# A change to a kernel

A Trainium2 kernel in Tile for eight cores. Each change is traced through the code before it is run; then its result is given, and at the end why.

## The inputs

From the reference program:

~~~python
D_MODEL = 1024
BATCH = 1
SEQ = 256
DEPTH = 2
GRID_W = 64
MIX_W = D_MODEL
EPS = 1e-6
D_RNN = MIX_W
RNN_BLOCKS = 4
RNN_BW = D_RNN // RNN_BLOCKS
CONV_A_W = 4
CONV_A_LEFT = 2
LRU_C = 8.0
N_HEADS = 8
N_KV = 2
HEAD_DIM = MIX_W // N_HEADS
GROUP = N_HEADS // N_KV
ROPE_THETA = 10000.0
Q_BLOCK = 128
D_CONV = MIX_W
CONV_C_W = 3
CONV_C_LEFT = 1
N_BRANCH = 3
IN_SIZES = (D_RNN, D_RNN,
            N_HEADS * HEAD_DIM, N_KV * HEAD_DIM, N_KV * HEAD_DIM, N_HEADS * HEAD_DIM,
            D_CONV, D_CONV, D_CONV, D_CONV,
            N_BRANCH * D_MODEL)
N_IN = sum(IN_SIZES)
kernel_name = "hybrid_rglru_gqa_shortconv_encoder"
_drawn_inputs = setup_float32
def setup_float32(seed: int = 0) -> dict:
    key = jax.random.key(0)
    ks = jax.random.split(key, 20)
    f32 = jnp.float32
    nrm = lambda k, shp, s: jax.random.normal(k, shp, f32) * s
    a8 = jax.random.uniform(ks[12], (DEPTH, 2, D_RNN), f32, minval=0.9, maxval=0.999)
    a = a8 ** (1.0 / LRU_C)
    lam = jnp.log(a) - jnp.log1p(-a)
    return {
        "x": nrm(ks[0], (BATCH, SEQ, D_MODEL), 1.0),
        "c": nrm(ks[1], (BATCH, D_MODEL), 1.0),
        "w_ada": nrm(ks[2], (DEPTH, D_MODEL, 3 * D_MODEL), 0.5 * D_MODEL ** -0.5),
        "b_ada": nrm(ks[3], (DEPTH, 3 * D_MODEL), 0.01),
        "norm_g": 1.0 + nrm(ks[4], (DEPTH, D_MODEL), 0.02),
        "w_in": nrm(ks[5], (DEPTH, D_MODEL, N_IN), D_MODEL ** -0.5),
        "conv_a_w": nrm(ks[6], (DEPTH, CONV_A_W, D_RNN), CONV_A_W ** -0.5),
        "conv_a_b": nrm(ks[7], (DEPTH, D_RNN), 0.01),
        "w_rg": nrm(ks[8], (DEPTH, 2, RNN_BLOCKS, RNN_BW, RNN_BW), RNN_BW ** -0.5),
        "b_rg": nrm(ks[9], (DEPTH, 2, D_RNN), 0.01),
        "w_ig": nrm(ks[10], (DEPTH, 2, RNN_BLOCKS, RNN_BW, RNN_BW), RNN_BW ** -0.5),
        "b_ig": nrm(ks[11], (DEPTH, 2, D_RNN), 0.01),
        "lru_lam": lam,
        "q_norm_g": 1.0 + nrm(ks[13], (DEPTH, HEAD_DIM), 0.02),
        "k_norm_g": 1.0 + nrm(ks[14], (DEPTH, HEAD_DIM), 0.02),
        "conv_c_w": nrm(ks[15], (DEPTH, CONV_C_W, D_CONV), CONV_C_W ** -0.5),
        "w_branch": nrm(ks[16], (DEPTH, N_BRANCH, MIX_W, D_MODEL), MIX_W ** -0.5),
        "w_out": nrm(ks[17], (DEPTH, D_MODEL, D_MODEL), D_MODEL ** -0.5),
    }
def setup_float32(seed=0):
    import zlib
    import numpy as np
    out = dict(_drawn_inputs(seed))
    spreads = {}
    factors = {'conv_a_b': 3.445, 'b_rg': 51.629, 'b_ig': 8.0, 'q_norm_g': 8.0, 'k_norm_g': 8.0}
    for name, (base, spread) in spreads.items():
        noise = np.random.default_rng([zlib.crc32(name.encode()), seed]).standard_normal(out[name].shape)
        drawn = base * np.exp(spread * noise) if base else spread * noise
        out[name] = __import__('jax').numpy.asarray(drawn.astype(out[name].dtype))
    for name, factor in factors.items():
        out[name] = (out[name] * factor).astype(out[name].dtype)
    return out
def setup_inputs():
    return {k: jnp.asarray(v).astype(jnp.bfloat16) for k, v in setup_float32(0).items()}
~~~

## The kernel

This version passes the check below.

~~~python
import numpy as np
from concourse import mybir
import concourse.bass as bass
BF = mybir.dt.bfloat16
F32 = mybir.dt.float32
ALU = mybir.AluOpType
AF = mybir.ActivationFunctionType
AX = mybir.AxisListType
S, D, L = 256, 1024, 2
EPS = 1e-6
ALL8 = ("core_a", "core_b", "hbm")
GROUPS = [list(range(8))]
OFF = {"xa": 0, "ga": 1024, "q": 2048, "k": 3072, "v": 3328, "gb": 3584, "xc": 4608,
       "bc": 5632, "cc": 6656, "gc": 7680, "m0": 8704, "m1": 9728, "m2": 10752}
def input_shard_spec():
    return {
        "w_ada": (None, None, ALL8),
        "b_ada": (None, ALL8),
        "conv_a_w": (None, None, ("core_a", "core_b")),
        "conv_a_b": (None, ("core_a", "core_b")),
        "w_rg": (None, None, ("core_a", "core_b"), None, "hbm"),
        "w_ig": (None, None, ("core_a", "core_b"), None, "hbm"),
        "b_rg": (None, None, ALL8),
        "b_ig": (None, None, ALL8),
        "lru_lam": (None, None, ALL8),
        "conv_c_w": (None, None, ALL8),
        "w_branch": (None, None, None, ALL8),
        "w_out": (None, None, ALL8),
    }
def rope_tables():
    half = 64
    inv = 10000.0 ** (-np.arange(0, half, 2, dtype=np.float32) / half)
    s = np.arange(S)
    ar = (s // 64).astype(np.float32)[:, None] * inv
    ac = (s % 64).astype(np.float32)[:, None] * inv
    cos = np.concatenate([np.cos(ar), np.cos(ar), np.cos(ac), np.cos(ac)], axis=1)
    sin = np.concatenate([np.sin(ar), -np.sin(ar), np.sin(ac), -np.sin(ac)], axis=1)
    return np.stack([cos, sin]).astype(np.float32)
PA = {"bada": (0, 6), "ng": (6, 16)}
PB = {}
_n = 0
for _nm, _c in (("caw", 16), ("cab", 4), ("brg", 4), ("big", 4), ("lam", 4), ("ccw", 6)):
    PB[_nm] = (_n, _c)
    _n += _c
NPA, NPB = 22, _n
DEPTH = 2
def ins_of(i):
    return getattr(i, "ins", i)
def kernel(tc, ins, outs):
    nc = tc.nc
    out = outs[0]
    from contextlib import ExitStack
    with ExitStack() as es:
        P = es.enter_context(tc.sbuf_pool(name="persist", bufs=1))
        W = es.enter_context(tc.sbuf_pool(name="work", bufs=1))
        W2 = es.enter_context(tc.sbuf_pool(name="work2", bufs=2))
        PM = es.enter_context(tc.psum_pool(name="pmm", bufs=8))
        pid_sp = nc.sync.partition_id()
        pid_dve = nc.vector.partition_id()
        pid_pool = nc.gpsimd.partition_id()
        def bank(nm, dt=F32):
            return PM.tile([128, 512 if dt == F32 else 1024], dt, name=nm, tag="mm")
        def rsqrt(y, x, shape):
            I32 = mybir.dt.int32
            t = W2.tile(shape, F32, name="nt%d" % shape[1])
            nc.vector.tensor_scalar(y.bitcast(I32), x.bitcast(I32), -0.5, float(0x5F3759DF), ALU.mult, ALU.add)
            for _ in range(2):
                nc.vector.tensor_tensor(t[:], y, y, ALU.mult)
                nc.vector.scalar_tensor_tensor(t[:], t[:], -0.5, x, ALU.mult, ALU.mult)
                nc.vector.scalar_tensor_tensor(y, t[:], 1.5, y, ALU.add, ALU.mult)
        xn = P.tile([128, 2, 1024], BF, name="xn")
        nc.scalar.dma_start(out=xn[:], in_=ins["x"][0].rearrange("(b p) d -> p b d", p=128))
        ct = P.tile([128, 8], BF, name="ct")
        nc.sync.dma_start(out=ct[:], in_=ins["c"][0].rearrange("(p k) -> p k", k=8))
        ident_d = nc.inline_tensor(np.eye(128, dtype=np.float32), name="ident_f")
        ident_f = P.tile([128, 128], F32, name="ident_f_sb")
        nc.sync.dma_start(out=ident_f[:], in_=ident_d[:])
        wada = []
        for l in range(L):
            wada.append(P.tile([128, 8, 384], BF, name=f"wada{l}"))
        for h in range(2):
            nc.sync.dma_start(out=wada[0][:, 4 * h:4 * h + 4], in_=ins["w_ada"][0].rearrange("(p k) c -> p k c", k=8)[:, 4 * h:4 * h + 4])
        prow = {0: P.tile([NPA, 128], BF, name="prowA"), 1: P.tile([NPB, 128], BF, name="prowB")}
        def prl(nm, ap, eng=None):
            g, T = (0, PA) if nm in PA else (1, PB)
            o, c = T[nm]
            (eng or nc.sync).dma_start(out=prow[g][o:o + c, :], in_=ap)
        prl("bada", ins["b_ada"].rearrange("l (j p) -> (l j) p", p=128), nc.scalar)
        prl("ng", ins["norm_g"].rearrange("l (k p) -> (l k) p", p=128), nc.scalar)
        rope_d = nc.inline_tensor(rope_tables(), name="rope")
        rope = P.tile([128, 2, 2, 128], F32, name="rope_sb")
        gqk = P.tile([128, 2, 2, 128], BF, name="gqk")
        GRP = ("xc", "cc", "gc", "bc", "gb", "ga", "m2", "m0", "m1")
        WT = []
        wq = []
        def wload(out, in_, l):
            d = nc.sync.dma_start(out=out, in_=in_)
            wq.append(d)
            if l == 1 and len(wq) > DEPTH:
                tc.add_manual_dep(ins_of(d), ins_of(wq[-1 - DEPTH]).name, mybir.DependencyInfo(mybir.DependencyClass.Sync, mybir.DependencyReason.DATA), reason="throttle")
        for l in range(L):
            wr = ins["w_in"][l].rearrange("(k p) c -> p k c", p=128)
            w = {}
            w["xa"] = P.tile([128, 8, 256], BF, name=f"wxa{l}")
            w["qkv"] = P.tile([128, 8, 384], BF, name=f"wqkv{l}")
            for g in GRP:
                w[g] = P.tile([128, 8, 128], BF, name=f"w{g}{l}")
            w["rg"] = P.tile([128, 2, 2, 128], BF, name=f"wrg{l}")
            w["ig"] = P.tile([128, 2, 2, 128], BF, name=f"wig{l}")
            w["br"] = P.tile([128, 3, 8, 128], BF, name=f"wbr{l}")
            w["out"] = P.tile([128, 8, 128], BF, name=f"wout{l}")
            WT.append(w)
            wload(out=w["xa"][:], in_=wr[:, :, bass.ds((pid_sp // 2) * 256, 256)], l=l)
            wload(out=w["qkv"][:, :, 0:128], in_=wr[:, :, bass.ds(OFF["q"] + pid_sp * 128, 128)], l=l)
            if l == 0:
                prl("caw", ins["conv_a_w"].rearrange("l t (j p) -> (l t j) p", p=128))
                prl("cab", ins["conv_a_b"].rearrange("l (j p) -> (l j) p", p=128))
                prl("brg", ins["b_rg"].rearrange("l r p -> (l r) p"))
                prl("big", ins["b_ig"].rearrange("l r p -> (l r) p"))
                prl("lam", ins["lru_lam"].rearrange("l r p -> (l r) p"))
                prl("ccw", ins["conv_c_w"].rearrange("l t p -> (l t) p"))
            wload(out=w["qkv"][:, :, 128:256], in_=wr[:, :, bass.ds(OFF["k"] + (pid_sp // 4) * 128, 128)], l=l)
            wload(out=w["qkv"][:, :, 256:384], in_=wr[:, :, bass.ds(OFF["v"] + (pid_sp // 4) * 128, 128)], l=l)
            if l == 0:
                nc.sync.dma_start(out=rope[:], in_=rope_d[:].rearrange("t (b p) d -> p t b d", p=128))
                nc.sync.dma_start(out=gqk[:, :, 0], in_=ins["q_norm_g"][:, :].partition_broadcast(128))
                nc.sync.dma_start(out=gqk[:, :, 1], in_=ins["k_norm_g"][:, :].partition_broadcast(128))
            for r in range(2):
                wload(out=w["rg"][:, r], in_=ins["w_rg"][l, r, 0].rearrange("(j p) c -> p j c", p=128), l=l)
            for r in range(2):
                wload(out=w["ig"][:, r], in_=ins["w_ig"][l, r, 0].rearrange("(j p) c -> p j c", p=128), l=l)
            for g in GRP:
                wload(out=w[g][:], in_=wr[:, :, bass.ds(OFF[g] + pid_sp * 128, 128)], l=l)
            for b in (2, 1, 0):
                wload(out=w["br"][:, b], in_=ins["w_branch"][l, b].rearrange("(p k) c -> p k c", k=8), l=l)
            wload(out=w["out"][:], in_=ins["w_out"][l].rearrange("(p k) c -> p k c", k=8), l=l)
            if l == 0:
                wload(out=wada[1][:], in_=ins["w_ada"][1].rearrange("(p k) c -> p k c", k=8), l=1)
        GB = {nm: P.tile([128, 8, S], BF, name="g_" + nm) for nm in ("yc", "ya", "yb", "mg")}
        MALL = [P.tile([128, 8, 3], F32, name=f"mall{l}") for l in range(L)]
        SG = P.tile([128, 8, 2], F32, name="sg")
        HT1 = P.tile([128, 8, S], BF, name="hT1")
        FIN = [P.tile([128, 1024], BF, name=f"fin{b}") for b in range(2)]
        cur = {}
        def open_block(bufs, n):
            cur["cm"] = tc.collective(replica_groups=GROUPS, shared_outs=[b[:] for b in bufs], sems=n)
            cur["cc"] = cur["cm"].__enter__()
        def close_block():
            cur["cm"].__exit__(None, None, None)
        def bcast(i, dst, src, pat):
            cc = cur["cc"]
            cc.remote_dma_broadcast_einops(dst[:], src, remote_sem=cc.sems[i], repeat=pat, sizes=({"b": 8} if "(a b)" in pat else None))
            cc.wait_inc(cc.sems[i], 16, acquire=[dst[:]])
            return dst
        NL = mybir.EngineType
        open_block([MALL[0], GB["yc"], GB["ya"], GB["yb"], GB["mg"], MALL[1], SG, HT1], 8)
        es1 = ExitStack()
        es1.enter_context(tc.manual_schedule(engines={NL.PE, NL.Activation, NL.DVE}))
        ident = P.tile([128, 128], BF, name="ident")
        nc.vector.tensor_copy(ident[:], ident_f[:])
        ones = P.tile([128, 128], BF, name="ones")
        nc.vector.memset(ones[:], 1.0)
        onesf = P.tile([128, 128], F32, name="onesf")
        nc.gpsimd.memset(onesf[:], 1.0)
        xap = P.tile([128, 2, S + 4], BF, name="xap")
        nc.gpsimd.memset(xap[:], 0.0)
        vcp = P.tile([128, S + 2], BF, name="vcp")
        nc.gpsimd.memset(vcp[:], 0.0)
        warm = P.tile([128, 1], F32, name="warm")
        nc.scalar.activation(warm[:], onesf[:, 0:1], AF.Tanh)
        ss = W.tile([128, 2], F32, name="ss")
        scr = W.tile([128, 2, 1024], BF, name="scr", tag="big")
        nc.scalar.activation(scr[:, 0], xn[:, 0], AF.Square, accum_out=ss[:, 0:1])
        nc.vector.scalar_tensor_tensor(scr[:, 1], xn[:, 1], 1.0, xn[:, 1], ALU.mult, ALU.mult, accum_out=ss[:, 1:2])
        def hilo_diag(rs, nm):
            hi = W.tile([128, 2], BF, name="hi" + nm)
            hif = W.tile([128, 2], F32, name="hif" + nm)
            lof = W.tile([128, 2], F32, name="lof" + nm)
            dg = W.tile([128, 2, 2, 128], BF, name="dg" + nm)
            nc.vector.tensor_copy(hi[:], rs)
            nc.vector.tensor_copy(hif[:], hi[:])
            nc.vector.tensor_tensor(lof[:], rs, hif[:], ALU.subtract)
            for b in range(2):
                nc.vector.tensor_scalar(dg[:, b, 0], ident[:], hif[:, b:b + 1], None, ALU.mult)
                nc.vector.tensor_scalar(dg[:, b, 1], ident[:], lof[:, b:b + 1], None, ALU.mult)
            return dg
        ptA = P.tile([128, NPA], F32, name="ptA")
        ppA = bank("ppA", BF)
        nc.tensor.transpose(ppA[:, 0:NPA], prow[0][:], ident[0:NPA, 0:NPA])
        nc.vector.tensor_copy(ptA[:], ppA[:, 0:NPA])
        G1, SH, HG, OWN = {}, {}, {}, {}
        def mods_a(l):
            mp = bank(f"modp{l}")
            for j in range(3):
                for k in range(8):
                    nc.tensor.matmul(mp[:, j:j + 1], lhsT=wada[l][:, k, j * 128:(j + 1) * 128], rhs=ct[:, k:k + 1],
                                     start=(k == 0), stop=(k == 7))
            ms = P.tile([128, 3], F32, name=f"mods{l}")
            nc.vector.tensor_tensor(ms[:], mp[:, 0:3], ptA[:, 3 * l:3 * l + 3], ALU.add)
            bcast(0 if l == 0 else 5, MALL[l], ms[:], "R p f -> S p R f")
        def mods_b(l):
            mf = MALL[l][:].rearrange("p r f -> p (r f)")
            g1 = P.tile([128, 8], F32, name=f"g1_{l}")
            nc.vector.scalar_tensor_tensor(g1[:], mf[:, 8:16], 1.0, ptA[:, 6 + 8 * l:14 + 8 * l], ALU.add, ALU.mult)
            hg = P.tile([128, 1], F32, name=f"hg_{l}")
            nc.vector.tensor_scalar(hg[:], mf[:, bass.ds(16 + pid_dve, 1)], 0.5, None, ALU.mult)
            own = P.tile([128, 2], F32, name=f"own_{l}")
            nc.vector.tensor_copy(own[:, 0:1], g1[:, bass.ds(pid_dve, 1)])
            nc.vector.tensor_copy(own[:, 1:2], mf[:, bass.ds(pid_dve, 1)])
            G1[l], SH[l], HG[l], OWN[l] = g1, mf[:, 0:8], hg, own
        ms_ = W.tile([128, 2], F32, name="ms_")
        nc.vector.tensor_scalar(ms_[:], ss[:], 1.0 / D, EPS, ALU.mult, ALU.add)
        rs = W.tile([128, 2], F32, name="rs")
        rsqrt(rs[:], ms_[:], [128, 2])
        mods_a(0)
        dg0 = hilo_diag(rs[:], "0")
        ptB = P.tile([128, NPB], F32, name="ptB")
        def col(nm, i):
            o, _ = PB[nm]
            return ptB[:, o + i:o + i + 1]
        hb = P.tile([128, 8], F32, name="hb")
        lc1 = P.tile([128, 4], F32, name="lc1")
        dga = [P.tile([128, 2, 4, 128], BF, name=f"dga{l}") for l in range(L)]
        dgc = [P.tile([128, 3, 128], BF, name=f"dgc{l}") for l in range(L)]
        ctab = [P.tile([128, 2, 2, 128], F32, name=f"ctab{l}") for l in range(L)]
        stab = [P.tile([128, 2, 2, 128], F32, name=f"stab{l}") for l in range(L)]
        def params_b():
            ppB = bank("ppB", BF)
            nc.tensor.transpose(ppB[:, 0:NPB], prow[1][:], ident[0:NPB, 0:NPB])
            nc.vector.tensor_copy(ptB[:], ppB[:, 0:NPB])
            o, _ = PB["brg"]
            nc.vector.tensor_scalar(hb[:], ptB[:, o:o + 8], 0.5, None, ALU.mult)
        sp = P.tile([128, 4, 4], F32, name="sp")
        def softplus_a():
            o, c = PB["lam"]
            lam = ptB[:, o:o + c]
            nc.vector.scalar_tensor_tensor(sp[:, 0, :], lam, -1.0, lam, ALU.mult, ALU.min)
            nc.vector.tensor_scalar(sp[:, 3, :], lam, -1.0, 0.0, ALU.mult, ALU.max)
            nc.scalar.activation(sp[:, 1, :], sp[:, 0, :], AF.Exp)
            nc.scalar.activation(sp[:, 2, :], sp[:, 1, :], AF.Ln, bias=1.0)
            nc.scalar.activation(warm[:], onesf[:, 0:1], AF.Tanh)
        def softplus_b():
            nc.vector.tensor_tensor(sp[:, 3, :], sp[:, 3, :], sp[:, 2, :], ALU.add)
            nc.vector.tensor_scalar(lc1[:], sp[:, 3, :], -4.0, None, ALU.mult)
        def diags(l):
            for j in range(2):
                for t in range(4):
                    nc.vector.tensor_scalar(dga[l][:, j, t], ident[:], col("caw", l * 8 + t * 2 + j), None, ALU.mult)
            for t in range(3):
                nc.vector.tensor_scalar(dgc[l][:, t], ident[:], col("ccw", l * 3 + t), None, ALU.mult)
        def tables(l):
            for b in range(2):
                for t in range(2):
                    nc.gpsimd.tensor_tensor(ctab[l][:, b, t], rope[:, 0, b], gqk[:, l, t], ALU.mult)
                    nc.gpsimd.tensor_tensor(stab[l][:, b, t], rope[:, 1, b], gqk[:, l, t], ALU.mult)
        hT = P.tile([128, 8, S], BF, name="hT0")
        tps = []
        for k2 in range(4):
            tp = bank("tpx")
            tpv = tp[:].rearrange("p (k s) -> p k s", k=2)
            tps.append(tpv)
            for kk in range(2):
                k = 2 * k2 + kk
                for b in range(2):
                    for hl in range(2):
                        nc.tensor.matmul(tpv[:, kk, b * 128:(b + 1) * 128], lhsT=xn[:, b, k * 128:(k + 1) * 128], rhs=dg0[:, b, hl],
                                         start=(hl == 0), stop=(hl == 1))
        mods_b(0)
        for k2 in range(4):
            tpv = tps[k2]
            k = 2 * k2
            nc.vector.tensor_scalar(hT[:, k], tpv[:, 0], G1[0][:, k:k + 1], SH[0][:, k:k + 1], ALU.mult, ALU.add)
            nc.scalar.activation(hT[:, k + 1], tpv[:, 1], AF.Identity, scale=G1[0][:, k + 1:k + 2], bias=SH[0][:, k + 1:k + 2])
        params_b()
        diags(0)
        tables(0)
        es1.close()
        AB = "R (a b) f -> S (R a) b f"
        isq = float(128 ** -0.5)
        xT = None
        xown = P.tile([128, 2, 128], BF, name="xown")
        nc.vector.tensor_copy(xown[:], xn[:, :, bass.ds(pid_dve * 128, 128)])
        def warm_pe(n):
            ps = bank("warmp")
            for _ in range(n):
                nc.tensor.matmul(ps[:, 0:S], lhsT=ident[:], rhs=dga[0][:, 0, 0:2].rearrange("p t c -> p (t c)"), start=True, stop=True)
        for l in range(L):
            if l == 1:
                open_block([GB["yc"], GB["ya"], GB["yb"], GB["mg"]] + FIN, 6)
            bi = 1 if l == 0 else 0
            w = WT[l]
            es2 = ExitStack()
            es2.enter_context(tc.manual_schedule(engines={NL.PE, NL.Activation, NL.DVE}))
            def proj(wt, sl=slice(0, 128), nm="pj"):
                ps = bank(nm)
                for k in range(8):
                    nc.tensor.matmul(ps[:, 0:S], lhsT=wt[:, k, sl], rhs=hT[:, k], start=(k == 0), stop=(k == 7))
                return ps[:, 0:S]
            ua = W.tile([128, 2, S], BF, name="ua")
            def conv_a(j):
                ps = bank("cvp")
                for t in range(4):
                    nc.tensor.matmul(ps[:, 0:S], lhsT=dga[l][:, j, t], rhs=xap[:, j, t:t + S], start=(t == 0), stop=(t == 3))
                return ps[:, 0:S]
            def qkv(b):
                ps = bank("qkvp")
                for k in range(8):
                    nc.tensor.matmul(ps[:, 0:384], lhsT=hT[:, k, b * 128:(b + 1) * 128], rhs=w["qkv"][:, k], start=(k == 0), stop=(k == 7))
                return ps
            rt = W.tile([128, 2, S], F32, name="rt")
            it = W.tile([128, 2, S], F32, name="it")
            def gate_mm(gi):
                ps = bank("gp")
                for r in range(2):
                    for j in range(2):
                        nc.tensor.matmul(ps[:, r * S:(r + 1) * S], lhsT=w[("rg", "ig")[gi]][:, r, j], rhs=ua[:, j], start=(j == 0), stop=(j == 1))
                return ps
            def gate_act(gi, ps):
                for r in range(2):
                    nc.scalar.activation((rt, it)[gi][:, r], ps[:, r * S:(r + 1) * S], AF.Tanh, scale=0.5,
                                         bias=hb[:, gi * 4 + l * 2 + r:gi * 4 + l * 2 + r + 1])
            a = W.tile([128, 2, S], F32, name="a")
            th = W.tile([128, 2, S], F32, name="th")
            den = W.tile([128, 2, S], F32, name="den")
            u = W.tile([128, 2, S], F32, name="u")
            hsc = W.tile([128, 2, S], F32, name="hsc")
            hs = W.tile([128, S], F32, name="hs")
            sq = W.tile([128, 4], F32, name="sq")
            vs = W.tile([128, 2, 128], BF, name="vs")
            qkr = W.tile([128, 2, 2, 128], F32, name="qkr")
            M1 = [W.tile([128, 256], F32, name=f"m1{b}") for b in range(2)]
            M2 = [W.tile([128, 256], F32, name=f"m2{b}") for b in range(2)]
            def sumsq(b, ps):
                for t in range(2):
                    scr2 = W2.tile([128, 128], BF, name="scr2")
                    nc.scalar.activation(scr2[:], ps[:, t * 128:(t + 1) * 128], AF.Square, accum_out=sq[:, 2 * t + b:2 * t + b + 1])
            def rope_mul(b, ps, which):
                m, tab = ((M1[b], ctab[l]), (M2[b], stab[l]))[which]
                nc.vector.tensor_tensor(m[:], ps[:, 0:256], tab[:, b].rearrange("p t d -> p (t d)"), ALU.mult)
            def rope_add(b):
                v4 = lambda ap: ap.rearrange("p (g o f) -> p g o f", o=2, f=32)
                nc.vector.tensor_tensor(v4(qkr[:, b].rearrange("p t d -> p (t d)")), v4(M1[b][:]), v4(M2[b][:])[:, :, ::-1], ALU.add)
            def silu_act(ps, nm):
                t = W.tile([128, S], F32, name=f"st_{nm}")
                nc.scalar.activation(t[:], ps, AF.Tanh, scale=0.5)
                return t
            def silu_mul(t, ps, nm):
                m = W.tile([128, S], F32, name=f"sm_{nm}")
                nc.vector.scalar_tensor_tensor(m[:], t[:], 1.0, ps, ALU.add, ALU.mult)
                return m
            ps = proj(w["xa"], slice(0, 128))
            nc.scalar.activation(xap[:, 0, 2:2 + S], ps, AF.Copy)
            if l == 0:
                softplus_a()
            ps = proj(w["xa"], slice(128, 256))
            nc.vector.tensor_copy(xap[:, 1, 2:2 + S], ps)
            qp0 = qkv(0)
            c0 = conv_a(0)
            c1_ = conv_a(1)
            nc.scalar.activation(ua[:, 0], c0, AF.Identity, bias=col("cab", l * 2))
            rope_mul(0, qp0, 0)
            nc.vector.tensor_scalar(ua[:, 1], c1_, col("cab", l * 2 + 1), None, ALU.add)
            qp1 = qkv(1)
            rope_mul(0, qp0, 1)
            sumsq(0, qp0)
            rope_add(0)
            if l == 0:
                softplus_b()
            gr = gate_mm(0)
            gi_ = gate_mm(1)
            gate_act(0, gr)
            rope_mul(1, qp1, 0)
            rope_mul(1, qp1, 1)
            rope_add(1)
            def lru_exp(r):
                c1 = lc1[:, l * 2 + r:l * 2 + r + 1]
                nc.scalar.activation(a[:, r], rt[:, r], AF.Exp, scale=c1, bias=c1)
                nc.scalar.activation(th[:, r], rt[:, r], AF.Tanh, scale=c1, bias=c1)
                nc.gpsimd.tensor_tensor(den[:, r], a[:, r], a[:, r], ALU.mult)
            lru_exp(0)
            sumsq(1, qp1)
            lru_exp(1)
            gate_act(1, gi_)
            rq = W.tile([128, 4], F32, name="rq")
            nc.vector.tensor_scalar(sq[:], sq[:], 1.0 / 128, EPS, ALU.mult, ALU.add)
            rsqrt(rq[:], sq[:], [128, 4])
            dk = W.tile([128, 2, 128], F32, name="dk")
            for b in range(2):
                nc.vector.tensor_scalar(dk[:, b], ident_f[:], rq[:, 2 + b:3 + b], None, ALU.mult)
            nq = W.tile([128, 2], F32, name="nq")
            nc.vector.tensor_scalar(nq[:], rq[:, 0:2], isq, None, ALU.mult)
            for r in range(2):
                nc.vector.scalar_tensor_tensor(den[:, r], den[:, r], 1.0, th[:, r], ALU.add, ALU.mult)
            uown = ua[:, bass.ds(pid_pool % 2, 1), :].rearrange("p o s -> p (o s)")
            for r in range(2):
                nc.gpsimd.tensor_tensor(u[:, r], it[:, r], uown, ALU.mult)
                nc.gpsimd.tensor_tensor(u[:, r], u[:, r], uown, ALU.add)
            xcs = W.tile([128, S], BF, name="xcs")
            bcs = W.tile([128, S], BF, name="bcs")
            ps = proj(w["xc"])
            nc.vector.tensor_copy(xcs[:], ps)
            ps = proj(w["cc"])
            nc.vector.tensor_tensor(vcp[:, 1:1 + S], ps, xcs[:], ALU.mult)
            tq = bank("tq")
            tqv = tq[:].rearrange("p (t s) -> p t s", t=2)
            for b in range(2):
                nc.tensor.transpose(tqv[:, 0, b * 128:(b + 1) * 128], qkr[:, b, 0], ident_f[:])
            gcp = proj(w["gc"])
            for b in range(2):
                nc.tensor.matmul(tqv[:, 1, b * 128:(b + 1) * 128], lhsT=qkr[:, b, 1], rhs=dk[:, b], start=True, stop=True)
            tc_ = silu_act(gcp, "c")
            qkT = W.tile([128, 2, S], F32, name="qkT")
            nc.vector.tensor_copy(qkT[:], tqv)
            nc.scalar.activation(den[:], den[:], AF.Sqrt, scale=-0.25)
            bcp = proj(w["bc"])
            nc.scalar.activation(bcs[:], bcp, AF.Copy)
            nc.scalar.activation(vs[:, 0], qp0[:, 256:384], AF.Copy)
            nc.scalar.activation(vs[:, 1], qp1[:, 256:384], AF.Copy)
            sc = bank("sc")
            scv = sc[:].rearrange("p (b s) -> p b s", b=2)
            for b in range(2):
                nc.tensor.matmul(scv[:, b], lhsT=qkT[:, 0, b * 128:(b + 1) * 128], rhs=qkT[:, 1], start=True, stop=True)
            cp = bank("ccp")
            for t in range(3):
                nc.tensor.matmul(cp[:, 0:S], lhsT=dgc[l][:, t], rhs=vcp[:, t:t + S], start=(t == 0), stop=(t == 2))
            mc = silu_mul(tc_, gcp, "c")
            gbp = proj(w["gb"])
            mx = W.tile([128, 2], F32, name="mx")
            nc.vector.tensor_reduce(mx[:], scv, AX.X, ALU.max)
            nc.vector.scalar_tensor_tensor(mx[:], mx[:], -1.0, nq[:], ALU.mult, ALU.mult)
            pe = W.tile([128, 2, S], F32, name="pe")
            pn = W.tile([128, 2, S], BF, name="pn")
            sm = W.tile([128, 2], F32, name="sm")
            for b in range(2):
                nc.scalar.activation(pe[:, b], scv[:, b], AF.Exp, scale=nq[:, b:b + 1], bias=mx[:, b:b + 1], accum_out=sm[:, b:b + 1])
            nc.vector.tensor_tensor(u[:, 0], u[:, 0], den[:, 0], ALU.mult)
            nc.vector.tensor_tensor_scan(hsc[:, 0], a[:, 0], u[:, 0], 0.0, ALU.mult, ALU.add)
            nc.vector.tensor_tensor(u[:, 1], u[:, 1], den[:, 1], ALU.mult)
            nc.vector.tensor_tensor_scan(hsc[:, 1, ::-1], a[:, 1, ::-1], u[:, 1, ::-1], 0.0, ALU.mult, ALU.add)
            nc.vector.tensor_tensor(mc[:], mc[:], bcs[:], ALU.mult)
            yc = W.tile([128, S], BF, name="yc")
            nc.vector.scalar_tensor_tensor(yc[:], cp[:, 0:S], 0.5, mc[:], ALU.mult, ALU.mult)
            yall = {}
            yall[2] = bcast(bi, GB["yc"], yc[:], AB)
            gap = proj(w["ga"])
            tb_ = silu_act(gbp, "b")
            ta_ = silu_act(gap, "a")
            nc.vector.reciprocal(sm[:], sm[:])
            for b in range(2):
                nc.vector.tensor_scalar(pn[:, b], pe[:, b], sm[:, b:b + 1], None, ALU.mult)
            tpp = bank("tpp", BF)
            tppv = tpp[:, 0:512].rearrange("p (j s) -> p j s", j=2)
            for j in range(2):
                for b in range(2):
                    nc.tensor.transpose(tppv[:, j, b * 128:(b + 1) * 128], pn[:, b, j * 128:(j + 1) * 128], ident[:])
            pT = W.tile([128, 2, S], BF, name="pT")
            nc.scalar.activation(pT[:], tppv, AF.Copy)
            nc.vector.tensor_tensor(hs[:], hsc[:, 0], hsc[:, 1], ALU.add)
            ma = silu_mul(ta_, gap, "a")
            ya = W.tile([128, S], BF, name="ya")
            nc.vector.scalar_tensor_tensor(ya[:], hs[:], 0.5, ma[:], ALU.mult, ALU.mult)
            yall[0] = bcast(bi + 1, GB["ya"], ya[:], AB)
            mt = {}
            def mgate(b):
                ps = proj(w[f"m{b}"])
                mt[b] = W.tile([128, S], F32, name=f"mt{b}")
                nc.scalar.activation(mt[b][:], ps, AF.Tanh, scale=0.5)
            mgate(2)
            op = bank("op")
            for j in range(2):
                nc.tensor.matmul(op[:, 0:S], lhsT=vs[:, j], rhs=pT[:, j], start=(j == 0), stop=(j == 1))
            mb = silu_mul(tb_, gbp, "b")
            yb = W.tile([128, S], BF, name="yb")
            nc.vector.scalar_tensor_tensor(yb[:], op[:, 0:S], 0.5, mb[:], ALU.mult, ALU.mult)
            yall[1] = bcast(bi + 2, GB["yb"], yb[:], AB)
            mgate(0)
            mgate(1)
            if l == 0:
                xT = P.tile([128, S], F32, name="xT0")
                tpo = bank("tpo", BF)
                for b in range(2):
                    nc.tensor.transpose(tpo[:, b * 128:(b + 1) * 128], xown[:, b], ident[:])
                nc.vector.tensor_copy(xT[:], tpo[:, 0:S])
            mg = W.tile([128, S], BF, name="mg")
            acc = None
            for b in (2, 0, 1):
                ps = bank("pbp")
                for k in range(8):
                    nc.tensor.matmul(ps[:, 0:S], lhsT=w["br"][:, b, k], rhs=yall[b][:, k], start=(k == 0), stop=(k == 7))
                t = W.tile([128, S], F32, name=f"pg{b}")
                nc.vector.scalar_tensor_tensor(t[:], mt[b][:], 1.0, ps[:, 0:S], ALU.add, ALU.mult)
                if acc is None:
                    acc = t
                else:
                    dst = mg if b == 1 else W.tile([128, S], F32, name="pgs")
                    nc.vector.tensor_tensor(dst[:], acc[:], t[:], ALU.add)
                    acc = dst
            mall_ = bcast(bi + 3, GB["mg"], mg[:], AB)
            if l == 0:
                mods_a(1)
                warm_pe(14)
                ps = bank("wop")
                for k in range(8):
                    nc.tensor.matmul(ps[:, 0:S], lhsT=w["out"][:, k], rhs=mall_[:, k], start=(k == 0), stop=(k == 7))
                xT1 = P.tile([128, S], F32, name="xT1")
                nc.vector.scalar_tensor_tensor(xT1[:], ps[:, 0:S], HG[l][:], xT[:], ALU.mult, ALU.add)
                xT = xT1
                sqx = W.tile([128, S], F32, name="sqx")
                nc.vector.tensor_tensor(sqx[:], xT1[:], xT1[:], ALU.mult)
                sp2 = bank("sp2")
                for b in range(2):
                    nc.tensor.matmul(sp2[:, b:b + 1], lhsT=sqx[:, b * 128:(b + 1) * 128], rhs=onesf[:, 0:1], start=True, stop=True)
                pay = W.tile([128, 2], F32, name="pay")
                nc.vector.tensor_copy(pay[:], sp2[:, 0:2])
                sg = bcast(6, SG, pay[:], "R p f -> S p R f")
                mods_b(1)
                warm_pe(24)
                ssr = W.tile([128, 2], F32, name="ssr")
                nc.vector.tensor_reduce(ssr[:], sg[:].rearrange("p r b -> p b r"), AX.X, ALU.add)
                ms1 = W.tile([128, 2], F32, name="ms1")
                nc.vector.tensor_scalar(ms1[:], ssr[:], 1.0 / D, EPS, ALU.mult, ALU.add)
                rs1 = W.tile([128, 2], F32, name="rs1")
                rsqrt(rs1[:], ms1[:], [128, 2])
                rp = bank("rp")
                dr = W.tile([128, 2, 128], F32, name="dr")
                for b in range(2):
                    nc.vector.tensor_scalar(dr[:, b], ident_f[:], rs1[:, b:b + 1], None, ALU.mult)
                    nc.tensor.matmul(rp[:, b * 128:(b + 1) * 128], lhsT=onesf[:], rhs=dr[:, b], start=True, stop=True)
                xg1 = W.tile([128, S], F32, name="xg1")
                nc.vector.tensor_tensor(xg1[:], xT1[:], rp[:, 0:S], ALU.mult)
                hown = W.tile([128, S], BF, name="hown")
                nc.vector.tensor_scalar(hown[:], xg1[:], OWN[1][:, 0:1], OWN[1][:, 1:2], ALU.mult, ALU.add)
                hT = bcast(7, HT1, hown[:], "R p f -> S p R f")
                tables(1)
                diags(1)
                x1n = P.tile([128, S], F32, name="x1n")
                tpo = bank("tpo1")
                for b in range(2):
                    nc.tensor.transpose(tpo[:, b * 128:(b + 1) * 128], xT[:, b * 128:(b + 1) * 128], ident_f[:])
                nc.vector.tensor_copy(x1n[:], tpo[:, 0:S])
                dh = W.tile([128, 128], F32, name="dh")
                nc.vector.tensor_scalar(dh[:], ident_f[:], HG[1][:], None, ALU.mult)
                hgp = bank("hgp")
                nc.tensor.matmul(hgp[:, 0:128], lhsT=onesf[:], rhs=dh[:], start=True, stop=True)
                hgB = P.tile([128, 128], F32, name="hgB")
                nc.vector.tensor_copy(hgB[:], hgp[:, 0:128])
                warm_pe(16)
                close_block()
            else:
                warm_pe(14)
                xf = W.tile([128, 2, 128], F32, name="xf")
                xo = W.tile([128, 2, 128], BF, name="xo")
                for b in range(2):
                    ps = bank("wop")
                    for k in range(8):
                        nc.tensor.matmul(ps[:, b * 128:(b + 1) * 128], lhsT=mall_[:, k, b * 128:(b + 1) * 128], rhs=w["out"][:, k], start=(k == 0), stop=(k == 7))
                    nc.vector.tensor_tensor(xf[:, b], ps[:, b * 128:(b + 1) * 128], hgB[:], ALU.mult)
                    nc.vector.tensor_tensor(xo[:, b], xf[:, b], x1n[:, b * 128:(b + 1) * 128], ALU.add)
                    bcast(4 + b, FIN[b], xo[:, b], "R p d -> S p (R d)")
                    nc.sync.dma_start(out=out[0, b * 128:(b + 1) * 128], in_=FIN[b][:])
                close_block()
            es2.close()
~~~

## The check

Each version is built for the chip and then run in the instruction-level simulator with its race detector on. The run must end, and the outputs must be finite and agree with the reference within bounds. A version can fail by a data race, a semaphore race, a deadlock, NaN or inf, wrong values, a read of memory that it has not written, or a refusal by the build. The simulator fills memory that was never written with NaN and refuses most reads of bytes that still belong to an earlier tile. Tile gives a tile its slot at its first write; tiles of one tag take their slots in the order in which the code first writes them, while other ready work may be reordered; a deadlock over slots is found when the kernel is built. The race detector takes semaphore waits and drains, with what follows from them, as order. Queue order serves between TensorE's matmuls and transposes, except in the row-tile case below; on another engine it does not order a compute instruction's write after an earlier compute instruction's read, whatever the distance. It also counts as data races, when nothing orders them, two engines on one PSUM bank and 32-partition quadrant, reads included; two matmuls from different row tiles of one tiling mode into one bank and quadrant; and two Pool instructions in which different Q7 cores both read or both write the same 16 partitions, the cores being counted from each operand's start partition. A wait on an engine's compute instruction covers its earlier compute instructions. Most reads of SBUF or PSUM bytes last written under another tensor's name are refused, padding included.

## Change 1, to the kernel above

~~~diff
--- before.py
+++ after.py
@@ -43,7 +43,6 @@
     PB[_nm] = (_n, _c)
     _n += _c
 NPA, NPB = 22, _n
-DEPTH = 2
 def ins_of(i):
     return getattr(i, "ins", i)
 def kernel(tc, ins, outs):
@@ -56,7 +55,6 @@
         W2 = es.enter_context(tc.sbuf_pool(name="work2", bufs=2))
         PM = es.enter_context(tc.psum_pool(name="pmm", bufs=8))
         pid_sp = nc.sync.partition_id()
-        pid_dve = nc.vector.partition_id()
         pid_pool = nc.gpsimd.partition_id()
         def bank(nm, dt=F32):
             return PM.tile([128, 512 if dt == F32 else 1024], dt, name=nm, tag="mm")
@@ -92,12 +90,15 @@
         gqk = P.tile([128, 2, 2, 128], BF, name="gqk")
         GRP = ("xc", "cc", "gc", "bc", "gb", "ga", "m2", "m0", "m1")
         WT = []
-        wq = []
-        def wload(out, in_, l):
+        gated = []
+        def wload(out, in_, l, after=None):
             d = nc.sync.dma_start(out=out, in_=in_)
-            wq.append(d)
-            if l == 1 and len(wq) > DEPTH:
-                tc.add_manual_dep(ins_of(d), ins_of(wq[-1 - DEPTH]).name, mybir.DependencyInfo(mybir.DependencyClass.Sync, mybir.DependencyReason.DATA), reason="throttle")
+            if after is not None and l == 1:
+                gated.append((d, after))
+        def release(name, ins):
+            for d, after in gated:
+                if after == name:
+                    tc.add_manual_dep(ins_of(d), ins_of(ins).name, mybir.DependencyInfo(mybir.DependencyClass.Sync, mybir.DependencyReason.DATA), reason="exchange first")
         for l in range(L):
             wr = ins["w_in"][l].rearrange("(k p) c -> p k c", p=128)
             w = {}
@@ -110,8 +111,8 @@
             w["br"] = P.tile([128, 3, 8, 128], BF, name=f"wbr{l}")
             w["out"] = P.tile([128, 8, 128], BF, name=f"wout{l}")
             WT.append(w)
-            wload(out=w["xa"][:], in_=wr[:, :, bass.ds((pid_sp // 2) * 256, 256)], l=l)
-            wload(out=w["qkv"][:, :, 0:128], in_=wr[:, :, bass.ds(OFF["q"] + pid_sp * 128, 128)], l=l)
+            wload(out=w["xa"][:], in_=wr[:, :, bass.ds((pid_sp // 2) * 256, 256)], l=l, after="yb")
+            wload(out=w["qkv"][:, :, 0:128], in_=wr[:, :, bass.ds(OFF["q"] + pid_sp * 128, 128)], l=l, after="yb")
             if l == 0:
                 prl("caw", ins["conv_a_w"].rearrange("l t (j p) -> (l t j) p", p=128))
                 prl("cab", ins["conv_a_b"].rearrange("l (j p) -> (l j) p", p=128))
@@ -119,23 +120,23 @@
                 prl("big", ins["b_ig"].rearrange("l r p -> (l r) p"))
                 prl("lam", ins["lru_lam"].rearrange("l r p -> (l r) p"))
                 prl("ccw", ins["conv_c_w"].rearrange("l t p -> (l t) p"))
-            wload(out=w["qkv"][:, :, 128:256], in_=wr[:, :, bass.ds(OFF["k"] + (pid_sp // 4) * 128, 128)], l=l)
-            wload(out=w["qkv"][:, :, 256:384], in_=wr[:, :, bass.ds(OFF["v"] + (pid_sp // 4) * 128, 128)], l=l)
+            wload(out=w["qkv"][:, :, 128:256], in_=wr[:, :, bass.ds(OFF["k"] + (pid_sp // 4) * 128, 128)], l=l, after="mg")
+            wload(out=w["qkv"][:, :, 256:384], in_=wr[:, :, bass.ds(OFF["v"] + (pid_sp // 4) * 128, 128)], l=l, after="mg")
             if l == 0:
                 nc.sync.dma_start(out=rope[:], in_=rope_d[:].rearrange("t (b p) d -> p t b d", p=128))
                 nc.sync.dma_start(out=gqk[:, :, 0], in_=ins["q_norm_g"][:, :].partition_broadcast(128))
                 nc.sync.dma_start(out=gqk[:, :, 1], in_=ins["k_norm_g"][:, :].partition_broadcast(128))
             for r in range(2):
-                wload(out=w["rg"][:, r], in_=ins["w_rg"][l, r, 0].rearrange("(j p) c -> p j c", p=128), l=l)
+                wload(out=w["rg"][:, r], in_=ins["w_rg"][l, r, 0].rearrange("(j p) c -> p j c", p=128), l=l, after="sg")
             for r in range(2):
-                wload(out=w["ig"][:, r], in_=ins["w_ig"][l, r, 0].rearrange("(j p) c -> p j c", p=128), l=l)
+                wload(out=w["ig"][:, r], in_=ins["w_ig"][l, r, 0].rearrange("(j p) c -> p j c", p=128), l=l, after="sg")
             for g in GRP:
-                wload(out=w[g][:], in_=wr[:, :, bass.ds(OFF[g] + pid_sp * 128, 128)], l=l)
-            for b in (2, 1, 0):
-                wload(out=w["br"][:, b], in_=ins["w_branch"][l, b].rearrange("(p k) c -> p k c", k=8), l=l)
-            wload(out=w["out"][:], in_=ins["w_out"][l].rearrange("(p k) c -> p k c", k=8), l=l)
-            if l == 0:
-                wload(out=wada[1][:], in_=ins["w_ada"][1].rearrange("(p k) c -> p k c", k=8), l=1)
+                wload(out=w[g][:], in_=wr[:, :, bass.ds(OFF[g] + pid_sp * 128, 128)], l=l, after="sg" if g in ("xc", "cc") else "hT")
+            for b in (2, 0, 1):
+                wload(out=w["br"][:, b], in_=ins["w_branch"][l, b].rearrange("(p k) c -> p k c", k=8), l=l, after="hT")
+                if l == 0 and b == 2:
+                    wload(out=wada[1][:], in_=ins["w_ada"][1].rearrange("(p k) c -> p k c", k=8), l=0)
+            wload(out=w["out"][:], in_=ins["w_out"][l].rearrange("(p k) c -> p k c", k=8), l=l, after="hT")
         GB = {nm: P.tile([128, 8, S], BF, name="g_" + nm) for nm in ("yc", "ya", "yb", "mg")}
         MALL = [P.tile([128, 8, 3], F32, name=f"mall{l}") for l in range(L)]
         SG = P.tile([128, 8, 2], F32, name="sg")
@@ -156,6 +157,7 @@
         open_block([MALL[0], GB["yc"], GB["ya"], GB["yb"], GB["mg"], MALL[1], SG, HT1], 8)
         es1 = ExitStack()
         es1.enter_context(tc.manual_schedule(engines={NL.PE, NL.Activation, NL.DVE}))
+        pid_dve = nc.vector.partition_id()
         ident = P.tile([128, 128], BF, name="ident")
         nc.vector.tensor_copy(ident[:], ident_f[:])
         ones = P.tile([128, 128], BF, name="ones")
@@ -238,7 +240,6 @@
             nc.vector.tensor_scalar(sp[:, 3, :], lam, -1.0, 0.0, ALU.mult, ALU.max)
             nc.scalar.activation(sp[:, 1, :], sp[:, 0, :], AF.Exp)
             nc.scalar.activation(sp[:, 2, :], sp[:, 1, :], AF.Ln, bias=1.0)
-            nc.scalar.activation(warm[:], onesf[:, 0:1], AF.Tanh)
         def softplus_b():
             nc.vector.tensor_tensor(sp[:, 3, :], sp[:, 3, :], sp[:, 2, :], ALU.add)
             nc.vector.tensor_scalar(lc1[:], sp[:, 3, :], -4.0, None, ALU.mult)
@@ -366,56 +367,59 @@
             rope_add(0)
             if l == 0:
                 softplus_b()
+                nc.scalar.activation(warm[:], onesf[:, 0:1], AF.Tanh)
             gr = gate_mm(0)
             gi_ = gate_mm(1)
             gate_act(0, gr)
             rope_mul(1, qp1, 0)
             rope_mul(1, qp1, 1)
             rope_add(1)
+            nc.vector.tensor_copy(vs[:, 0], qp0[:, 256:384])
+            nc.vector.tensor_copy(vs[:, 1], qp1[:, 256:384])
             def lru_exp(r):
                 c1 = lc1[:, l * 2 + r:l * 2 + r + 1]
                 nc.scalar.activation(a[:, r], rt[:, r], AF.Exp, scale=c1, bias=c1)
                 nc.scalar.activation(th[:, r], rt[:, r], AF.Tanh, scale=c1, bias=c1)
                 nc.gpsimd.tensor_tensor(den[:, r], a[:, r], a[:, r], ALU.mult)
+            sumsq(1, qp1)
             lru_exp(0)
-            sumsq(1, qp1)
             lru_exp(1)
             gate_act(1, gi_)
             rq = W.tile([128, 4], F32, name="rq")
-            nc.vector.tensor_scalar(sq[:], sq[:], 1.0 / 128, EPS, ALU.mult, ALU.add)
-            rsqrt(rq[:], sq[:], [128, 4])
             dk = W.tile([128, 2, 128], F32, name="dk")
-            for b in range(2):
-                nc.vector.tensor_scalar(dk[:, b], ident_f[:], rq[:, 2 + b:3 + b], None, ALU.mult)
             nq = W.tile([128, 2], F32, name="nq")
-            nc.vector.tensor_scalar(nq[:], rq[:, 0:2], isq, None, ALU.mult)
-            for r in range(2):
-                nc.vector.scalar_tensor_tensor(den[:, r], den[:, r], 1.0, th[:, r], ALU.add, ALU.mult)
+            def newton_steps():
+                nc.vector.tensor_scalar(sq[:], sq[:], 1.0 / 128, EPS, ALU.mult, ALU.add)
+                rsqrt(rq[:], sq[:], [128, 4])
+                for b in range(2):
+                    nc.vector.tensor_scalar(dk[:, b], ident_f[:], rq[:, 2 + b:3 + b], None, ALU.mult)
+                nc.vector.tensor_scalar(nq[:], rq[:, 0:2], isq, None, ALU.mult)
             uown = ua[:, bass.ds(pid_pool % 2, 1), :].rearrange("p o s -> p (o s)")
             for r in range(2):
                 nc.gpsimd.tensor_tensor(u[:, r], it[:, r], uown, ALU.mult)
                 nc.gpsimd.tensor_tensor(u[:, r], u[:, r], uown, ALU.add)
             xcs = W.tile([128, S], BF, name="xcs")
             bcs = W.tile([128, S], BF, name="bcs")
-            ps = proj(w["xc"])
-            nc.vector.tensor_copy(xcs[:], ps)
-            ps = proj(w["cc"])
-            nc.vector.tensor_tensor(vcp[:, 1:1 + S], ps, xcs[:], ALU.mult)
-            tq = bank("tq")
-            tqv = tq[:].rearrange("p (t s) -> p t s", t=2)
-            for b in range(2):
-                nc.tensor.transpose(tqv[:, 0, b * 128:(b + 1) * 128], qkr[:, b, 0], ident_f[:])
+            qkT = W.tile([128, 2, S], F32, name="qkT")
+            xcp = proj(w["xc"])
+            tq = [bank("tq"), bank("tk")]
+            for b in range(2):
+                nc.tensor.transpose(tq[0][:, b * 128:(b + 1) * 128], qkr[:, b, 0], ident_f[:])
+            ccp = proj(w["cc"])
             gcp = proj(w["gc"])
-            for b in range(2):
-                nc.tensor.matmul(tqv[:, 1, b * 128:(b + 1) * 128], lhsT=qkr[:, b, 1], rhs=dk[:, b], start=True, stop=True)
             tc_ = silu_act(gcp, "c")
-            qkT = W.tile([128, 2, S], F32, name="qkT")
-            nc.vector.tensor_copy(qkT[:], tqv)
+            nc.vector.tensor_copy(xcs[:], xcp)
+            nc.vector.tensor_tensor(vcp[:, 1:1 + S], ccp, xcs[:], ALU.mult)
+            newton_steps()
+            nc.vector.tensor_copy(qkT[:, 0], tq[0][:, 0:S])
+            for r in range(2):
+                nc.vector.scalar_tensor_tensor(den[:, r], den[:, r], 1.0, th[:, r], ALU.add, ALU.mult)
+            for b in range(2):
+                nc.tensor.matmul(tq[1][:, b * 128:(b + 1) * 128], lhsT=qkr[:, b, 1], rhs=dk[:, b], start=True, stop=True)
+            bcp = proj(w["bc"])
             nc.scalar.activation(den[:], den[:], AF.Sqrt, scale=-0.25)
-            bcp = proj(w["bc"])
-            nc.scalar.activation(bcs[:], bcp, AF.Copy)
-            nc.scalar.activation(vs[:, 0], qp0[:, 256:384], AF.Copy)
-            nc.scalar.activation(vs[:, 1], qp1[:, 256:384], AF.Copy)
+            nc.scalar.activation(warm[:], onesf[:, 0:1], AF.Tanh)
+            nc.vector.tensor_copy(qkT[:, 1], tq[1][:, 0:S])
             sc = bank("sc")
             scv = sc[:].rearrange("p (b s) -> p b s", b=2)
             for b in range(2):
@@ -423,8 +427,9 @@
             cp = bank("ccp")
             for t in range(3):
                 nc.tensor.matmul(cp[:, 0:S], lhsT=dgc[l][:, t], rhs=vcp[:, t:t + S], start=(t == 0), stop=(t == 2))
+            gbp = proj(w["gb"])
+            gap = proj(w["ga"])
             mc = silu_mul(tc_, gcp, "c")
-            gbp = proj(w["gb"])
             mx = W.tile([128, 2], F32, name="mx")
             nc.vector.tensor_reduce(mx[:], scv, AX.X, ALU.max)
             nc.vector.scalar_tensor_tensor(mx[:], mx[:], -1.0, nq[:], ALU.mult, ALU.mult)
@@ -433,6 +438,9 @@
             sm = W.tile([128, 2], F32, name="sm")
             for b in range(2):
                 nc.scalar.activation(pe[:, b], scv[:, b], AF.Exp, scale=nq[:, b:b + 1], bias=mx[:, b:b + 1], accum_out=sm[:, b:b + 1])
+            nc.scalar.activation(bcs[:], bcp, AF.Copy)
+            tb_ = silu_act(gbp, "b")
+            ta_ = silu_act(gap, "a")
             nc.vector.tensor_tensor(u[:, 0], u[:, 0], den[:, 0], ALU.mult)
             nc.vector.tensor_tensor_scan(hsc[:, 0], a[:, 0], u[:, 0], 0.0, ALU.mult, ALU.add)
             nc.vector.tensor_tensor(u[:, 1], u[:, 1], den[:, 1], ALU.mult)
@@ -442,9 +450,6 @@
             nc.vector.scalar_tensor_tensor(yc[:], cp[:, 0:S], 0.5, mc[:], ALU.mult, ALU.mult)
             yall = {}
             yall[2] = bcast(bi, GB["yc"], yc[:], AB)
-            gap = proj(w["ga"])
-            tb_ = silu_act(gbp, "b")
-            ta_ = silu_act(gap, "a")
             nc.vector.reciprocal(sm[:], sm[:])
             for b in range(2):
                 nc.vector.tensor_scalar(pn[:, b], pe[:, b], sm[:, b:b + 1], None, ALU.mult)
@@ -471,7 +476,9 @@
                 nc.tensor.matmul(op[:, 0:S], lhsT=vs[:, j], rhs=pT[:, j], start=(j == 0), stop=(j == 1))
             mb = silu_mul(tb_, gbp, "b")
             yb = W.tile([128, S], BF, name="yb")
-            nc.vector.scalar_tensor_tensor(yb[:], op[:, 0:S], 0.5, mb[:], ALU.mult, ALU.mult)
+            yb_i = nc.vector.scalar_tensor_tensor(yb[:], op[:, 0:S], 0.5, mb[:], ALU.mult, ALU.mult)
+            if l == 0:
+                release("yb", yb_i)
             yall[1] = bcast(bi + 2, GB["yb"], yb[:], AB)
             mgate(0)
             mgate(1)
@@ -493,8 +500,10 @@
                     acc = t
                 else:
                     dst = mg if b == 1 else W.tile([128, S], F32, name="pgs")
-                    nc.vector.tensor_tensor(dst[:], acc[:], t[:], ALU.add)
+                    mg_i = nc.vector.tensor_tensor(dst[:], acc[:], t[:], ALU.add)
                     acc = dst
+            if l == 0:
+                release("mg", mg_i)
             mall_ = bcast(bi + 3, GB["mg"], mg[:], AB)
             if l == 0:
                 mods_a(1)
@@ -511,7 +520,7 @@
                 for b in range(2):
                     nc.tensor.matmul(sp2[:, b:b + 1], lhsT=sqx[:, b * 128:(b + 1) * 128], rhs=onesf[:, 0:1], start=True, stop=True)
                 pay = W.tile([128, 2], F32, name="pay")
-                nc.vector.tensor_copy(pay[:], sp2[:, 0:2])
+                release("sg", nc.vector.tensor_copy(pay[:], sp2[:, 0:2]))
                 sg = bcast(6, SG, pay[:], "R p f -> S p R f")
                 mods_b(1)
                 warm_pe(24)
@@ -529,7 +538,7 @@
                 xg1 = W.tile([128, S], F32, name="xg1")
                 nc.vector.tensor_tensor(xg1[:], xT1[:], rp[:, 0:S], ALU.mult)
                 hown = W.tile([128, S], BF, name="hown")
-                nc.vector.tensor_scalar(hown[:], xg1[:], OWN[1][:, 0:1], OWN[1][:, 1:2], ALU.mult, ALU.add)
+                release("hT", nc.vector.tensor_scalar(hown[:], xg1[:], OWN[1][:, 0:1], OWN[1][:, 1:2], ALU.mult, ALU.add))
                 hT = bcast(7, HT1, hown[:], "R p f -> S p R f")
                 tables(1)
                 diags(1)
~~~

### Trace

1. Hunks, in order.
 - `DEPTH` goes. `pid_dve` moves inside the first manual region.
 - `wload` drops the depth throttle. It records `(d, after)` for l == 1, and `release` later adds a Sync edge from each recorded load to one DVE instruction.
 - The `br` load order becomes 2, 0, 1. `wada[1]` is loaded right after `br` 2 of layer 0.
 - The `warm` Tanh moves after `softplus_b`.
 - The `vs` copies move from ACT to DVE. `sumsq(1)` goes before `lru_exp(0)`.
 - The Newton work becomes a function called later. `tq` becomes two banks, and `qkT` is copied in halves.
 - A second `warm` Tanh follows the Sqrt. `gb` and `ga` are projected earlier. `bcs`, `tb_` and `ta_` follow the exponentials.
 - `yb_i`, `mg_i`, the `pay` copy and the `hown` op become release points.

2. Names. `DEPTH` was read only in the old `wload`, which is gone. `wq` has no reader left. `pid_dve` is next read in `mods_b`, first called as `mods_b(0)` after the assignment, then by `xown` and `mods_b(1)`. The parameter `ins` of `release` shadows the inputs only inside that function. `ins_of(ins).name` unwraps as the old code unwrapped DMA results. `mg_i` is set for b = 0 and b = 1, because b = 2 takes the `acc is None` branch. After the loop it is therefore the add that writes `mg`.

3. Can the gated loads form a cycle? A load of layer 1 now waits for a DVE instruction traced later. The question is whether any release instruction needs a gated byte.
 - "yb" gates `wxa1` and the q part of `wqkv1`. Layer 0 reads only `WT[0]`.
 - "mg" gates the k and v parts of `wqkv1`. `mg_i` needs `w["br"]` of layer 0, which is ungated because of `l == 1` in the condition.
 - "sg" gates `wrg1`, `wig1`, `wxc1` and `wcc1`. `pay` needs `xT1`, hence `w["out"]` of layer 0 and `HG[0]`.
 - "hT" gates the other groups, `br` and `out` of layer 1. `hown` needs `OWN[1]`, from `mods_b(1)`, from `MALL[1]`, from `mods_a(1)`, from `wada[1]`.
 The last is the dangerous one. Its load is called with `l=0` and no `after`, so it is never put in `gated`. `tables(1)` and `diags(1)` read `gqk`, `rope` and `ptB`, all loaded ungated. The graph is acyclic.

4. Could SP's in-order queue close a cycle all the same? SP is not in `engines={NL.PE, NL.Activation, NL.DVE}`, so its loads are placed by readiness. A gated load becomes ready only once its DVE instruction is scheduled, and the ungated `wada[1]` need not sit behind it. Across cores every release point needs only broadcasts issued earlier: `pay` needs the peers' `mg`, and `hown` their `sg`. Those sends need no gated layer-1 weights. Whether `add_manual_dep` accepts an edge to a later-traced instruction, across the opening of the collective, is not in the printed lines. The call takes a name and the edge is drawn in the pass pipeline, which does not require trace order.

5. Are the weights still ordered before their reads? The PE reads of layer 1 keep their tracked dependencies on the DMAs that write the tiles. Removing the throttle removes only an edge between loads. Each weight tile has its own name in a bufs=1 pool, so no load overwrites another's slot. `br` slices are indexed by `b`, so the new order changes no address.

6. PSUM slots, 8 of tag "mm". First writes per layer: pj, pj, qp0, cv0, cv1, qp1, gr, gi (8 live at most), then xc, tq, cc, gc, tk, bc, sc, cp, gb, ga, tpp, m2, op.
 - xc takes the first pj, freed by the ACT copy. tq takes the second, freed by the DVE copy.
 - cc and gc take the conv banks, freed by the two `ua` writes.
 - At tk, `dk` must exist. DVE has then passed the `vs` copies (qp0 and qp1 free once both sumsq have run), `xcs` and `vcp` (xc and cc free). None of these needs tk.
 - At ga the live banks are gc until `mc`, bc until `bcs`, sc until the exponentials, cp until `yc`, then gb and ga: six. tk is freed by `qkT[:, 1]` before the sc matmuls can run.
 - tpp follows `pn`, which needs `sm`, so sc is free. At op the live ones are gb, ga (freed by `ma`, traced before it), m2 and tpp: room remains.
 The `tk` tile is requested before cc and gc but written after them; the slot comes at first write, so this does no harm.

7. Engine orders. ACT: `sumsq(0)`, warm, `gate_act(0)`, `sumsq(1)`, `lru_exp(0)`, `lru_exp(1)`, `gate_act(1)`, `tc_`, Sqrt, warm, two Exp, `bcs`, `tb_`, `ta_`, `pT`. DVE: `vs`, `xcs`, `vcp`, Newton, `qkT[:, 0]`, den, `qkT[:, 1]`, mc, mx, u and scans, `mc*bcs`, `yc`. Does any of these precede its producer in the text? Sqrt follows both den updates. `qkT[:, 1]` follows the tk matmuls, which follow `dk`. The final `mc` product follows `bcs`. Every producer is textually earlier, so the in-order streams agree with one common order and do not deadlock over data.

8. Values on the moved reads. `newton_steps` reads all of `sq`: columns 0 and 2 from `sumsq(0)`, 1 and 3 from `sumsq(1)`, both earlier. The matmuls into `tq[1]` write columns 0:256 with start=True and the copy reads exactly `0:S`. The transposes into `tq[0]` likewise fill 0:256 before its copy. `vs` is read by the `op` matmuls after both halves are written. `den` goes through gpsimd square, DVE, Sqrt, then the product with `u`, as before.

9. Bank conflicts. qp0 and qp1 are read by ACT (`sumsq`) and DVE (`rope_mul`, `vs`). gbp and gap are read by ACT Tanh and by DVE `silu_mul`. These are two engines on one bank, which the Trainium skill's PSUM page calls a collision even for reads. Each pair reads one pool tile, and Tile's same-bank tracker serializes it. Splitting tq from tk removes a bank shared by q and k work and adds no sharing.

10. Operands. The `vs` copies are PSUM to SBUF on DVE with one tensor input, allowed. `warm` reads `onesf[:, 0:1]`, set by the Pool memset, and the repeated writes of `warm` are on ACT with tracked dependencies. `vs` of layer 1 takes its slot after layer 0's `op` matmuls, far earlier in DVE's stream. No new tile beyond one PSUM bank name appears, so SBUF does not grow.

11. Weighing. No fault was found. The riskiest new access is the layer-1 weight load held behind a later DVE instruction. What keeps it from a cycle is `wload(out=wada[1][:], ..., l=0)` together with the `l == 1` test. The remaining doubt is the builder's treatment of edges to later-traced instructions, which would appear as a build-time deadlock. The forecast is a pass.

Verdict before the run: it passes the check (chance of passing: 82 in 100).

### Result

The version passed the check.

## Why change 1 passed

A near version deadlocked:

~~~text
concourse.bass_interp.DeadlockException: Deadlock detected!
Tile ccp_554 (needed by I-555, InstMatmult from kernel.py::420) is waiting for a slot of tag 'mm' of pool 'pmm' (bufs=8); all of that tag's slots are held by pj_518, pj_527, pj_540, qkvp_428, qkvp_450, sc_551, tk_515, tq_514.
If the tiles on a line above must be live at the same time, raise bufs= for their tag or give some of them another tag.
Core 0, ins I-187, InstDMACopy from kernel.py::95 deadlocked waiting for instruction I-654, InstTensorScalarPtr from kernel.py::479 to complete in instruction I-187
[cut]
~~~

From that version to this one:

~~~diff
--- before.py
+++ after.py
@@ -375,4 +375,6 @@
             rope_mul(1, qp1, 1)
             rope_add(1)
+            nc.vector.tensor_copy(vs[:, 0], qp0[:, 256:384])
+            nc.vector.tensor_copy(vs[:, 1], qp1[:, 256:384])
             def lru_exp(r):
                 c1 = lc1[:, l * 2 + r:l * 2 + r + 1]
@@ -407,4 +409,10 @@
             gcp = proj(w["gc"])
             tc_ = silu_act(gcp, "c")
+            nc.vector.tensor_copy(xcs[:], xcp)
+            nc.vector.tensor_tensor(vcp[:, 1:1 + S], ccp, xcs[:], ALU.mult)
+            newton_steps()
+            nc.vector.tensor_copy(qkT[:, 0], tq[0][:, 0:S])
+            for r in range(2):
+                nc.vector.scalar_tensor_tensor(den[:, r], den[:, r], 1.0, th[:, r], ALU.add, ALU.mult)
             for b in range(2):
                 nc.tensor.matmul(tq[1][:, b * 128:(b + 1) * 128], lhsT=qkr[:, b, 1], rhs=dk[:, b], start=True, stop=True)
@@ -412,4 +420,5 @@
             nc.scalar.activation(den[:], den[:], AF.Sqrt, scale=-0.25)
             nc.scalar.activation(warm[:], onesf[:, 0:1], AF.Tanh)
+            nc.vector.tensor_copy(qkT[:, 1], tq[1][:, 0:S])
             sc = bank("sc")
             scv = sc[:].rearrange("p (b s) -> p b s", b=2)
@@ -421,11 +430,4 @@
             gbp = proj(w["gb"])
             gap = proj(w["ga"])
-            nc.vector.tensor_copy(xcs[:], xcp)
-            nc.vector.tensor_tensor(vcp[:, 1:1 + S], ccp, xcs[:], ALU.mult)
-            newton_steps()
-            nc.vector.tensor_copy(qkT[:, 0], tq[0][:, 0:S])
-            for r in range(2):
-                nc.vector.scalar_tensor_tensor(den[:, r], den[:, r], 1.0, th[:, r], ALU.add, ALU.mult)
-            nc.vector.tensor_copy(qkT[:, 1], tq[1][:, 0:S])
             mc = silu_mul(tc_, gcp, "c")
             mx = W.tile([128, 2], F32, name="mx")
@@ -440,6 +442,4 @@
             tb_ = silu_act(gbp, "b")
             ta_ = silu_act(gap, "a")
-            nc.scalar.activation(vs[:, 0], qp0[:, 256:384], AF.Copy)
-            nc.scalar.activation(vs[:, 1], qp1[:, 256:384], AF.Copy)
             nc.vector.tensor_tensor(u[:, 0], u[:, 0], den[:, 0], ALU.mult)
             nc.vector.tensor_tensor_scan(hsc[:, 0], a[:, 0], u[:, 0], 0.0, ALU.mult, ALU.add)
~~~

This reordering could most easily break where in-order engines share eight "mm" banks. Now `nc.vector.tensor_tensor(vcp[:, 1:1 + S], ccp, xcs[:], ALU.mult)` stands before the `cp` matmuls that read `vcp`, and `newton_steps()` before the tk matmuls that read `dk`. Both `qkT` copies also precede the sc matmuls. Every reader thus follows its writer, and DVE frees banks as PE advances.

In the near version these writers stood after `gap = proj(w["ga"])`. The `vcp` write was therefore a write after the `cp` matmuls' read and had to wait for them, yet it alone frees the cc bank.

The message's eight holders fit one by one: qp0 and qp1 (their `vs` copies sat on ACT behind the exponentials), tq and tk (`qkT` copies behind the `vcp` write), likely pj_518, pj_527 and pj_540 for cc, gc and bc, and sc. The xc bank is absent because the `xcs` copy could run. `ccp_554` was the ninth tile.

The deciding rule comes from the code (program order in `manual_schedule`) and the message (`bufs=8`). The I-187 line is a consequence: likely a gated load waiting for `yb_i`. Without the slot deadlock, the sc and tk matmuls would have read `qkT` and `dk` before their writers (not run).

The trace in hindsight. Step 7 decided it: "Every producer is textually earlier". Step 6 supplied the bank count, and recounting gives the same: at most eight banks at gi, six live at ga.

Step 10 has a false phrase: layer 0's `op` matmuls are "far earlier in DVE's stream". They run on PE; DVE holds only the `vs` writes, so the reuse rests on a tracked PE-to-DVE dependency.

Step 4 left acceptance of an edge to a later-traced instruction to unprinted builder behaviour. The pass settles that it builds and completes here. Step 3's acyclic gating through the ungated `wada[1]` also stands.

Step 9 relied on Tile's same-bank tracking; the simulator reported no conflict, which settles nothing about the chip.

To carry over. When work is reordered under a manual schedule with a full PSUM tag, check that each writer stands before its reader in the text, and that, of the instructions freeing the tag's banks, at least one does not wait, directly or behind its queue, for the matmul needing the next bank.
